# Seven-product block multiply: a second schedule in `seven` that keeps the shared products in PSUM banks

A Trainium2 kernel in Tile, reviewed for correctness before it was run.

## The reference

~~~python
import math
import jax, jax.numpy as jnp
from jax import lax
import numpy as np
D_MODEL = 2048
BATCH = 1
SEQ = 256
DEPTH = 1
D_MIX = D_MODEL
D_LRU = D_MIX // 2
D_SC = D_MIX - D_LRU
N_LRU_HEADS = 8
LRU_HEAD_DIM = D_LRU // N_LRU_HEADS
N_SC_HEADS = 8
LRU_CONV_WIDTH = 4
SC_CONV_WIDTH = 3
LRU_C = 8.0
D_FF = 5632
FFN_RESIDUAL_SCALE = 0.5
NORM_EPS = 1e-6
D_IN_PROJ = 2 * D_LRU + 3 * D_SC
kernel_name = "hawk_shortconv_macaron_hybrid"
def rms_norm(x, gain):
    xf = x.astype(jnp.float32)
    var = jnp.mean(xf * xf, axis=-1, keepdims=True)
    return (xf * lax.rsqrt(var + NORM_EPS) * gain.astype(jnp.float32)).astype(x.dtype)
def swiglu_ffn(x, w_gate, w_up, w_down):
    return (jax.nn.silu(x @ w_gate) * (x @ w_up)) @ w_down
def causal_depthwise_conv(x, w):
    K = w.shape[0]
    S = x.shape[1]
    xp = jnp.pad(x, ((0, 0), (K - 1, 0), (0, 0)))
    y = xp[:, 0:S] * w[0]
    for k in range(1, K):
        y = y + xp[:, k:k + S] * w[k]
    return y
def _lru_combine(left, right):
    a_l, b_l = left
    a_r, b_r = right
    return a_l * a_r, a_r * b_l + b_r
def rg_lru(x, w_a, b_a, w_i, b_i, lam):
    Bsz, S, W = x.shape
    xh = x.reshape(Bsz, S, N_LRU_HEADS, LRU_HEAD_DIM)
    r = jax.nn.sigmoid(jnp.einsum('bshi,hij->bshj', xh, w_a) + b_a).reshape(Bsz, S, W)
    i = jax.nn.sigmoid(jnp.einsum('bshi,hij->bshj', xh, w_i) + b_i).reshape(Bsz, S, W)
    log_a = -LRU_C * r.astype(jnp.float32) * jax.nn.softplus(-lam.astype(jnp.float32))
    a = jnp.exp(log_a)
    mult = jnp.sqrt(-jnp.expm1(2.0 * log_a))
    u = mult * (i * x).astype(jnp.float32)
    _, h = lax.associative_scan(_lru_combine, (a, u), axis=1)
    return h.astype(x.dtype)
def setup_inputs(seed: int = 0) -> dict:
    key = jax.random.key(seed)
    ks = jax.random.split(key, 32)
    f32 = jnp.float32
    def normal(k, shape, fan_in):
        return jax.random.normal(k, shape, f32) * (fan_in ** -0.5)
    def gain(k, shape):
        return 1.0 + 0.02 * jax.random.normal(k, shape, f32)
    def small(k, shape):
        return 0.01 * jax.random.normal(k, shape, f32)
    L = DEPTH
    a0 = jax.random.uniform(ks[13], (L, D_LRU), f32, 0.9, 0.999) ** (1.0 / LRU_C)
    lru_lambda = jnp.log(a0) - jnp.log1p(-a0)
    return {
        "x": jax.random.normal(ks[0], (BATCH, SEQ, D_MODEL), f32),
        "ffn1_norm": gain(ks[1], (L, D_MODEL)),
        "ffn1_w_gate": normal(ks[2], (L, D_MODEL, D_FF), D_MODEL),
        "ffn1_w_up": normal(ks[3], (L, D_MODEL, D_FF), D_MODEL),
        "ffn1_w_down": normal(ks[4], (L, D_FF, D_MODEL), D_FF),
        "mix_norm": gain(ks[5], (L, D_MODEL)),
        "w_in": normal(ks[6], (L, D_MODEL, D_IN_PROJ), D_MODEL),
        "lru_conv_w": normal(ks[7], (L, LRU_CONV_WIDTH, D_LRU), LRU_CONV_WIDTH),
        "lru_conv_b": small(ks[8], (L, D_LRU)),
        "lru_w_a": normal(ks[9], (L, N_LRU_HEADS, LRU_HEAD_DIM, LRU_HEAD_DIM), LRU_HEAD_DIM),
        "lru_b_a": small(ks[10], (L, N_LRU_HEADS, LRU_HEAD_DIM)),
        "lru_w_i": normal(ks[11], (L, N_LRU_HEADS, LRU_HEAD_DIM, LRU_HEAD_DIM), LRU_HEAD_DIM),
        "lru_b_i": small(ks[12], (L, N_LRU_HEADS, LRU_HEAD_DIM)),
        "lru_lambda": lru_lambda,
        "sc_conv_w": normal(ks[14], (L, SC_CONV_WIDTH, D_SC), SC_CONV_WIDTH),
        "lru_out_norm": gain(ks[15], (L, D_LRU)),
        "sc_out_norm": gain(ks[16], (L, D_SC)),
        "w_out": normal(ks[17], (L, D_MIX, D_MODEL), D_MIX),
        "ffn2_norm": gain(ks[18], (L, D_MODEL)),
        "ffn2_w_gate": normal(ks[19], (L, D_MODEL, D_FF), D_MODEL),
        "ffn2_w_up": normal(ks[20], (L, D_MODEL, D_FF), D_MODEL),
        "ffn2_w_down": normal(ks[21], (L, D_FF, D_MODEL), D_FF),
        "final_norm": gain(ks[22], (D_MODEL,)),
    }
def reference(x, ffn1_norm, ffn1_w_gate, ffn1_w_up, ffn1_w_down, mix_norm, w_in,
              lru_conv_w, lru_conv_b, lru_w_a, lru_b_a, lru_w_i, lru_b_i, lru_lambda,
              sc_conv_w, lru_out_norm, sc_out_norm, w_out,
              ffn2_norm, ffn2_w_gate, ffn2_w_up, ffn2_w_down, final_norm):
    for l in range(DEPTH):
        x = x + FFN_RESIDUAL_SCALE * swiglu_ffn(rms_norm(x, ffn1_norm[l]),
                                                ffn1_w_gate[l], ffn1_w_up[l], ffn1_w_down[l])
        z = rms_norm(x, mix_norm[l]) @ w_in[l]
        o = 0
        lru_x = z[..., o:o + D_LRU]; o += D_LRU
        lru_gate = z[..., o:o + D_LRU]; o += D_LRU
        sc_b = z[..., o:o + D_SC]; o += D_SC
        sc_c = z[..., o:o + D_SC]; o += D_SC
        sc_x = z[..., o:o + D_SC]
        xc = causal_depthwise_conv(lru_x, lru_conv_w[l]) + lru_conv_b[l]
        h = rg_lru(xc, lru_w_a[l], lru_b_a[l], lru_w_i[l], lru_b_i[l], lru_lambda[l])
        y_lru = h * jax.nn.gelu(lru_gate, approximate=True)
        y_sc = sc_b * causal_depthwise_conv(sc_c * sc_x, sc_conv_w[l])
        y = jnp.concatenate([rms_norm(y_lru, lru_out_norm[l]),
                             rms_norm(y_sc, sc_out_norm[l])], axis=-1)
        x = x + y @ w_out[l]
        x = x + FFN_RESIDUAL_SCALE * swiglu_ffn(rms_norm(x, ffn2_norm[l]),
                                                ffn2_w_gate[l], ffn2_w_up[l], ffn2_w_down[l])
    return rms_norm(x, final_norm)
_drawn_inputs = setup_inputs
def setup_inputs(seed=0):
    import zlib
    import numpy as np
    out = dict(_drawn_inputs(seed))
    spreads = {}
    factors = {'ffn1_norm': 4.861,
     'lru_b_a': 49.762,
     'lru_b_i': 30.866,
     'lru_out_norm': 109.378,
     'sc_out_norm': 110.947,
     'ffn2_norm': 27.404,
     'final_norm': 22.639}
    for name, (base, spread) in spreads.items():
        noise = np.random.default_rng([zlib.crc32(name.encode()), seed]).standard_normal(out[name].shape)
        drawn = base * np.exp(spread * noise) if base else spread * noise
        out[name] = __import__('jax').numpy.asarray(drawn.astype(out[name].dtype))
    for name, factor in factors.items():
        out[name] = (out[name] * factor).astype(out[name].dtype)
    return out
~~~

## The kernel before

This version passed the check below.

Parts that the change does not touch are left out, as marked.

~~~python
import math
from collections import deque
from contextlib import ExitStack
import concourse.bass as bass
import concourse.tile as tile
from concourse import mybir
from concourse._compat import with_exitstack
from concourse.masks import make_identity
F32 = mybir.dt.float32
F32R = mybir.dt.float32r
AF = mybir.ActivationFunctionType
ALU = mybir.AluOpType
AX = mybir.AxisListType
P = 128
D = 2048
S = 256
FF = 5632
NT = S // P
KD = D // P
KF = FF // P
CW = 512
NC_D = D // CW
UK = 4
NH = 8
EPS = 1e-6
SQRT_FLOOR = 2.0**-114
class Engine:
    pinned = False
    def __init__(self, tc, engine):
        self.tc, self.engine, self.held = tc, engine, False
    def __getattr__(self, name):
        def call(*args, **kwargs):
# ... lines 33 to 36 left out
def hybrid_block(ctx: ExitStack, tc: tile.TileContext, a: dict, out: bass.AP):
    nc = tc.nc
    Engine.pinned = False
    dve, act, pe, sp = (Engine(tc, e) for e in (nc.vector, nc.scalar, nc.tensor, nc.sync))
    sp.held = True
    x = a["x"][0]
    out = out[0]
# ... lines 44 to 50 left out
    def pump(budget):
        owed[0] = min(owed[0], 0.0) + budget
        while pending and owed[0] > 0:
            cost, fn = pending.popleft()
            fn()
            owed[0] -= cost
    const = ctx.enter_context(tc.tile_pool(name="const", bufs=1, side="left"))
    splits = ctx.enter_context(tc.tile_pool(name="splits", bufs=2, side="left"))
    bigs = ctx.enter_context(tc.tile_pool(name="bigs", bufs=10, side="left"))
    stream = ctx.enter_context(tc.tile_pool(name="stream", bufs=1, side="right"))
    raws = ctx.enter_context(tc.tile_pool(name="raws", bufs=3, side="right"))
    work = ctx.enter_context(tc.tile_pool(name="work", bufs=2, side="right"))
    psum = ctx.enter_context(tc.tile_pool(name="psum", bufs=8, space=bass.MemoryType.PSUM))
    def bank(name):
        return psum.tile([P, 512], F32, tag="ps", name=name)
    def f32(ap):
        return ap.bitcast(F32)
    xres = stream.tile([P, NT, D], F32, name="xres")
    def load_x(c, begin=0, end=CW):
        cs = slice(c * CW + begin, c * CW + end)
        sp.dma_start(xres[:, :, cs], x[:, cs].rearrange("(t p) d -> p t d", p=P))
    ident = const.tile([P, P], F32, name="ident")
    make_identity(nc, ident)
    ones = const.tile([P, P], F32, name="ones")
    dve.memset(ones, 1.0)
    early = const.tile([P, 1], F32, name="early")
    act.activation(early, ones[:, :1], AF.Sqrt)
    idle = bank("idle")
    def keep_busy(n):
        for _ in range(n):
            pe.matmul(idle[:, :P], ones, ones, start=True, stop=True)
    pe.held = True
    keep_busy(6)
    vec = {}
    def load_vectors(group, name, engine, after=None):
        n = sum(g[2] for g in group)
        rows = const.tile([n, P], F32, name=f"rows_{name}")
        cols = const.tile([P, n], F32, name=f"cols_{name}")
        at = 0
        if after is not None:
            engine.tensor_copy(rows[:, :1], after[:n, :1])
        for key, ap, k in group:
# ... lines 93 to 102 left out
    first_turn()
    pe.held = False
    turns = []
    def load_more(after):
# ... lines 107 to 134 left out
    def big(name):
        return bigs.tile([P, UK, 2 * S], F32R, tag="big", name=name)
# ... lines 137 to 141 left out
    def load(src, name, pieces=((0, UK),), loaded=None, kept=False):
        if kept and extra[0] is not bigs:
            raw = extra[0].tile([P, UK, CW], F32, tag="kept", name=f"raw_{name}", bufs=2)
        elif kept:
            raw = bigs.tile([P, UK, CW], F32, tag="big", name=f"raw_{name}")
        else:
            raw = raws.tile([P, UK, CW], F32, tag="raw", name=f"raw_{name}")
# ... lines 149 to 153 left out
    def split_tiles(name):
        pool, bufs = splits, 2
        if extra:
            turn_of["split"] += 1
            if turn_of["split"] % 3 == 0:
                if extra[0] is bigs:
                    return [big(f"{part}_{name}") for part in ("hi", "lo")]
                pool, bufs = extra[0], 1
        return [pool.tile([P, UK, CW], F32R, tag=part, name=f"{part}_{name}", bufs=bufs) for part in ("hi", "lo")]
    def low_part(raw, hi, lo):
        dve.tensor_tensor(lo, raw, f32(hi), op=ALU.subtract)
    def blocks(hi, lo):
        return [(hi[:, j, :], lo[:, j, :]) for j in range(UK)]
    def parts_of(raw, name):
        hi, lo = split_tiles(name)
        for h in (slice(0, 2), slice(2, UK)):
            act.copy(hi[:, h, :], raw[:, h, :])
        low_part(raw, hi, lo)
        return blocks(hi, lo)
    def unit(src, name):
        return parts_of(load(src, name), name)
    def stationary(tile, t):
        return [(tile[:, j, t * P : (t + 1) * P], tile[:, j, S + t * P : S + (t + 1) * P]) for j in range(UK)]
    def multiply(targets, blk, apart=False, middle=None, late=None, pieces=(range(UK),), within=None):
        more = dict(skip_group_check=True) if apart else {}
        for js in pieces:
            for i, (ps, st, begin, _) in enumerate(targets):
                if within and js is pieces[-1] and i == len(targets) - 1:
                    within()
                for j in js:
                    pe.matmul(ps, st[j][0], blk[j][0], start=begin and j == 0, stop=False, **more)
                    pe.matmul(ps, st[j][1], blk[j][0], start=False, stop=False, **more)
        if middle:
            middle()
        for i, (ps, st, _, end) in enumerate(targets):
            if late and i == len(targets) - 1:
                late()
            for j in range(UK):
                pe.matmul(ps, st[j][0], blk[j][1], start=False, stop=end and j == UK - 1, **more)
    class Norm:
        def __init__(self, name, gain):
# ... lines 195 to 197 left out
            self.ss = work.tile([P, NT, NC_D], F32, tag="ss", name=f"ss_{name}")
        def squares(self, c, ts=range(NT)):
            for t in ts:
                junk = work.tile([P, CW], F32, tag="junk", name=f"junk_{self.name}_{c}_{t}", bufs=1)
# ... lines 202 to 204 left out
        def transposed(self, k, src, whole):
# ... lines 206 to 210 left out
            parts = [
                lambda: act.activation(hi, pt, AF.Copy, scale=g),
                lambda: dve.scalar_tensor_tensor(lo, pt, g, f32(hi), op0=ALU.mult, op1=ALU.subtract),
            ]
            if self.exact is not None and k < 2 * UK:
                v = self.exact[:, k % UK, k // UK * S : (k // UK + 1) * S]
                parts.append(lambda: act.activation(v, pt, AF.Copy, scale=g))
# ... lines 218 to 224 left out
        def turn_in_steps(self, c, src, whole):
            made = [self.transposed(UK * c + j, [z[:, j * P : (j + 1) * P] for z in src], whole) for j in range(UK)]
            return [lambda i=i: [m[i]() for m in made] for i in range(2)]
        def later(self, c, turn=True):
            if turn:
                defer(1.6, lambda: self.turn(range(4 * c, 4 * c + 4)))
            defer(0.1, lambda: self.squares(c))
        def factor(self):
            tot = work.tile([P, NT], F32, tag="tot", name=f"tot_{self.name}")
            dve.reduce_sum(tot, self.ss, axis=AX.X)
            self.r = inv_sqrt(tot, D, self.name)
        def diagonals(self):
            self.diag = [work.tile([P, P], F32, tag="diag", name=f"diag_{self.name}_{t}") for t in range(NT)]
            for t in range(NT):
                dve.tensor_scalar(self.diag[t], ident, self.r[:, t : t + 1], None, op0=ALU.mult)
        def rows(self):
            pb = bank(f"pb_{self.name}")
            for t in range(NT):
                pe.matmul(pb[:, t * P : (t + 1) * P], ones, self.diag[t], start=True, stop=True)
            self.bc = work.tile([P, S], F32, tag="bc", name=f"bc_{self.name}")
            dve.tensor_copy(self.bc, pb[:, :S])
    def inv_sqrt(tot, n, name, w=NT):
        def t(tag):
            return work.tile([P, w], F32, tag=f"{tag}{w}", name=f"{tag}_{name}")
        v, s, y, q, r = (t(tag) for tag in "vsyqr")
        dve.tensor_scalar(v, tot, 1.0 / n, EPS, op0=ALU.mult, op1=ALU.add)
        act.activation(s, v, AF.Sqrt)
        dve.reciprocal(y, s)
        dve.tensor_tensor(q, y, y, op=ALU.mult)
        dve.scalar_tensor_tensor(q, q, -0.5, v, op0=ALU.mult, op1=ALU.mult)
        dve.scalar_tensor_tensor(r, q, 1.5, y, op0=ALU.add, op1=ALU.mult)
        return r
    def columns(w, c0, xT, name, first=None):
        ps = [bank(f"ps_{name}_{f}") for f in range(4)]
        for u in range(KD // UK):
            blk = unit(w[u * UK * P : (u + 1) * UK * P, c0 : c0 + CW], f"{name}_{u}")
            for part in range(2):
                for j in range(UK):
                    x = xT[u][:, j, :]
                    for f in range(4):
                        wf = blk[j][part][:, f * P : (f + 1) * P]
                        if part == 0:
                            pe.matmul(ps[f], wf, x, start=u == 0 and j == 0, stop=False)
                        else:
                            end = u == KD // UK - 1 and j == UK - 1
                            pe.matmul(ps[f][:, :S], wf, x[:, :S], start=False, stop=end)
            if u == 0 and first:
                first()
            pump(1.9)
        return ps
    def product(w, c, us, y, name, stagger=False, between=None):
        ps = [bank(f"ps_{name}_{t}") for t in range(NT)]
        cs = slice(c * CW, (c + 1) * CW)
        late = []
        for i, u in enumerate(us):
            blk = unit(w[u * UK * P : (u + 1) * UK * P, cs], f"{name}_{u}")
            begin, end = i == 0, i == len(us) - 1
            if stagger and i >= len(us) - 2:
                late.append((u, blk, begin, end))
            else:
                multiply([(ps[t], stationary(y(u), t), begin, end) for t in range(NT)], blk)
            if between:
                between(i)
            pump(1.5)
        for t in range(NT):
            for i, (u, blk, begin, end) in enumerate(late):
                if t < NT - 1:
                    multiply([(ps[t], stationary(y(u), t), begin, end)], blk)
                elif not end:
                    multiply([(ps[t], stationary(y(u), t), begin, i == len(late) - 2)], blk)
                else:
                    for o in (slice(0, CW // 2), slice(CW // 2, CW)):
                        ps.append(bank(f"ps_{name}_last")[:, : CW // 2])
                        multiply([(ps[-1], stationary(y(u), t), True, True)], [(h[:, o], l[:, o]) for h, l in blk])
        return ps
    def seven_of(sf, x0, x1, v, spare, parts, meanwhile=None):
        a11, a12, a21, a22 = v[0, 0], v[0, 1], v[1, 0], v[1, 1]
        parts = dict(zip((4, 5, 6, 2), parts))
        quads = {4: spare, 5: a11, 6: a21, 2: a12}
        sf.update({0: stationary(x0, 0), 1: stationary(x1, 0), 3: stationary(x1, 1)})
        def high(i):
            hi, lo = parts[i]
            act.copy(hi, quads[i])
            sf[i] = [(hi[:, j, :], lo[:, j, :]) for j in range(UK)]
        def low(i):
            hi, lo = parts[i]
            dve.tensor_tensor(lo, quads[i], f32(hi), op=ALU.subtract)
        def two():
            dve.tensor_tensor(a21, a11, a21, op=ALU.subtract)
            dve.tensor_tensor(a11, spare, a11, op=ALU.subtract)
        def last():
            dve.tensor_tensor(a12, a12, a11, op=ALU.subtract)
        dve.tensor_tensor(spare, a21, a22, op=ALU.add)
        high(4)
        if meanwhile:
            meanwhile()
        low(4)
        return two, last, high, low
    def quad(tile):
        return tile.rearrange("p (j c) -> p j c", j=UK)
    def seven(w, rows, cols, sf, xs, name, keep, done, between=None, early=False, own=None, factor=None):
        apart = {}
        if own:
            a, c = (bank(f"ps_{name}_{n}") for n in "ac")
            apart.update({(t, 1): bank(f"ps_{name}_x{t}1") for t in range(NT)})
            d, e = bank(f"ps_{name}_d"), None
            apart.update({(t, 0): bank(f"ps_{name}_x{t}0") for t in range(NT)})
        else:
            a, c, e, d = (bank(f"ps_{name}_{n}") for n in "aced")
        def get(u, n, kept=False):
            src = w[u * UK * P : (u + 1) * UK * P, cols[n] : cols[n] + CW]
            return load(src, f"{name}_{u}{n}", kept=kept)
        (r0, r1), two = rows, len(xs) > 1
        w11, w12 = get(r0, 0, True), get(r0, 1, True)
        b2, w22 = get(xs[0][0], 1), get(r1, 1)
        b3 = get(xs[1][0], 1) if two else None
        a2, w21 = get(xs[0][0], 0), get(r1, 0)
        a3 = get(xs[1][0], 0) if two else None
        def snap(ps, n):
            s = keep(f"{n}_{name}")
            if factor:
                act.activation(s, ps, AF.Copy, scale=factor[n])
            else:
                act.copy(s, ps)
            return s
        def product_of(i, raw, ps, begin=False, end=True, blk=None):
            multiply([(ps, sf[i], begin, end)], blk or parts_of(raw, f"{name}_p{i}"), True)
        def usual(i, raw, n, *targets, first=None):
            blk = first or parts_of(raw, f"{name}_x{i}{n}")
            if own:
                last = i == len(xs) - 1
                targets = [(apart[t, n], t, i == 0, last) for t in range(NT)]
            multiply([(ps, stationary(xs[i][1], t), b, z) for ps, t, b, z in targets], blk, True)
            if own and last:
                for t in range(NT):
                    own(t, n, apart[t, n])
        product_of(0, w11, a, True)
        dve.tensor_tensor(w11, w12, w11, op=ALU.subtract)
        if early:
            between("first sum")
        product_of(4, w11, c, True)
        blk = None
        if early:
            between("second product")
            hi, lo = split_tiles(f"{name}_x01")
            act.copy(hi, b2)
            s1 = snap(a, "s1")
            dve.tensor_tensor(w11, w22, w11, op=ALU.subtract)
            low_part(b2, hi, lo)
            blk = blocks(hi, lo)
        else:
            s1 = snap(a, "s1")
        s5 = snap(c, "s5")
        if between:
            between(0)
        usual(0, b2, 1, (e, 1, True, not two), (c, 0, False, False), first=blk)
        if between:
            between(1)
        if not early:
            dve.tensor_tensor(w11, w22, w11, op=ALU.subtract)
        if between:
            between("sum")
        product_of(5, w11, a)
        blk = blk2 = None
        if early:
            blk = parts_of(b3, f"{name}_x11")
            hi2, lo2 = split_tiles(f"{name}_p2")
            act.copy(hi2, w22)
            blk2 = blocks(hi2, lo2)
        u2 = snap(a, "u2")
        if between:
            between(2)
        if two:
            usual(1, b3, 1, (e, 1, False, True), (c, 0, False, False), first=blk)
        if early:
            between("third sum")
        dve.tensor_tensor(w12, w22, w12, op=ALU.subtract)
        if early:
            low_part(w22, hi2, lo2)
            between("third low")
        product_of(6, w12, a)
        u3 = snap(a, "u3")
        if early:
            between("fifth product")
        done(1, 1, e, [u3, s5])
        product_of(2, w22, c, blk=blk2)
        done(0, 1, c, [u2])
        usual(0, a2, 0, (d, 0, True, False), (a, 1, False, False))
        dve.tensor_tensor(w11, w21, w11, op=ALU.subtract)
        product_of(3, w11, a, end=own is not None or not two)
        if early:
            between("sixth product")
        if two:
            usual(1, a3, 0, (a, 1, False, True), (d, 0, False, False))
        done(1, 0, a, [])
        product_of(1, w21, d, own is not None)
        done(0, 0, d, [s1])
    def ffn(tag, norm, after, opening=False):
        with tc.tile_pool(name=f"ffn{tag}", bufs=1, side="left") as fp:
            more_from(fp)
            wg, wu, wd = (a[f"ffn{tag}_w_{s}"][0] for s in ("gate", "up", "down"))
            def keep(name, dt=F32):
                return fp.tile([P, CW], dt, tag="keep", name=name, bufs=13)
            hidden = {}
            turned = {}
            waiting = []
            def turn_hidden(u, t, h, again):
                if u not in hidden:
                    hidden[u] = big(f"h{tag}_{u}")
                pt = bank(f"ph{tag}_{u}_{t}")
                for j in range(UK):
                    pe.transpose(pt[:, j * P : (j + 1) * P], h[:, j * P : (j + 1) * P], ident)
                pt = pt.rearrange("p (j c) -> p j c", j=UK)
                hi = hidden[u][:, :, t * P : (t + 1) * P]
                lo = hidden[u][:, :, S + t * P : S + (t + 1) * P]
                act.copy(hi, pt)
                dve.tensor_tensor(lo, pt, f32(hi), op=ALU.subtract)
                if again:
                    act.copy(quad(h), pt)
                    turned[u, t] = quad(h)
            def settle():
                while waiting:
                    turn_hidden(*waiting.pop(0))
            units, vs, sf, xn = {}, {}, {}, {}
            def scaled(c):
                xn[c] = [keep(f"xn{tag}_{c}_{t}") for t in range(NT)]
                for t in range(NT):
                    r = norm.r[:, t : t + 1]
                    act.activation(xn[c][t], xres[:, t, c * CW : (c + 1) * CW], AF.Copy, scale=r)
            def turn_scaled(c):
                units[c] = big(f"x{tag}_{c}")
                return norm.turn_in_steps(c, xn[c], units[c])
            def turn_both(c):
                for part in turn_scaled(c):
                    part()
            def scale_banks(m, engine):
                for t in range(NT):
                    r = norm.r[:, t : t + 1]
                    if engine is act:
                        act.activation(ps[m, t], ps[m, t], AF.Copy, scale=r)
                    else:
                        dve.tensor_scalar(ps[m, t], ps[m, t], r, None, op0=ALU.mult)
            def room(u):
                for t in range(NT):
                    vs[t, u] = quad(keep(f"v{tag}_{u}_{t}"))
            def plain(u):
                x = f32(norm.xT[u])
                room(u)
                for t in range(NT):
                    dve.tensor_tensor(
                        vs[t, u], x[:, :, t * P : (t + 1) * P], x[:, :, S + t * P : S + (t + 1) * P], op=ALU.add
                    )
# ... lines 477 to 480 left out
            def split(u):
                units[u] = big(f"x{tag}_{u}")
                for t in range(NT):
                    if (u, t) == (0, 1):
                        continue
                    hi, lo = (units[u][:, :, o + t * P : o + (t + 1) * P] for o in (0, S))
                    act.copy(hi, vs[t, u])
                    dve.tensor_tensor(lo, vs[t, u], f32(hi), op=ALU.subtract)
            def normalise(u):
                scale(u)
                split(u)
            def sums(meanwhile=None):
                if not left:
                    pair = [big(f"xs{tag}_{i}") for i in range(2)]
                    halves = [(b[:, :, o : o + P], b[:, :, o + P : o + S]) for b in pair for o in (0, S)]
                    spare = quad(keep(f"spare{tag}"))
                    left.append(seven_of(sf, units[0], units[1], vs, spare, halves, meanwhile))
                else:
                    two, last, high, low = left.pop()
                    two()
                    for i in (5, 6):
                        high(i)
# ... lines 503 to 519 left out
            def joint(u, m, blk, *more):
                x = norm.xT[u] if u < 2 else units[u]
                multiply([(ps[m, t], stationary(x, t), u == 0, u % 2 == 1) for t in range(NT)], blk, True, *more)
            def begin():
                raw, parts = {}, {}
# ... lines 525 to 529 left out
                def high(u, m, pieces=ends):
                    for i, e in pieces:
                        act.copy(parts[u, m][0][:, i:e, :], raw[u, m][:, i:e, :])
                def low(u, m, pieces=((0, UK),)):
                    for i, e in pieces:
# ... lines 535 to 540 left out
                def products(j):
                    hi, lo = blocks(*parts[0, "g"])[j]
                    for w, n in ((hi, 2), (lo, 1)):
                        for t in range(NT):
                            for i, y in enumerate(stationary(norm.xT[0], t)[j][:n]):
                                pe.matmul(ps["g", t], y, w, start=(j, i) == (0, 0) and w is hi, stop=False, skip_group_check=True)
                quarters = tuple((j, j + 1) for j in range(UK))
                fetch(0, "g", quarters, lambda i: load_x(0, 2 * P) if i == 1 else None)
# ... lines 549 to 620 left out
            if opening:
                Engine.pinned = True
                begin()
            else:
# ... lines 625 to 632 left out
            def first_hidden():
                for t in range(NT):
                    sg = keep(f"sg{tag}_0_{t}")
                    act.activation(sg, ps["g", t], AF.Silu)
                    dve.tensor_tensor(sg, ps["u", t], sg, op=ALU.mult)
                    waiting.append((0, t, sg, False))
                if opening:
                    load_more(sg)
            if not opening:
                first_hidden()
            def down(last):
# ... lines 644 to 664 left out
                for c in (0, 3):
                    end = last and tag == 2 and c == NC_D - 1
                    ps = product(
                        wd, c, us[:-2] + [n, m], hidden.get, f"d{tag}_{m}_{c}", end,
                        (lambda i: settle()) if c == 0 else None,
                    )
                    Engine.pinned = end
                    if end:
                        finish(c, ps)
                    else:
                        for t in range(NT):
                            update(c, t, ps[t])
                    if c == 0:
                        sh = {}
                        two, last_sum, high, low = seven_of(
                            sh, hidden[m], hidden[n],
                            {(t, i): turned[u, t] for t in range(NT) for i, u in ((0, m), (1, n))},
                            quad(keep(f"hspare{tag}_{m}")),
                            [[quad(keep(f"hs{tag}_{m}_{i}_{z}", F32R)) for z in range(2)] for i in range(4)],
                        )
                        two()
                        high(5)
                        low(5)
                        def others(i):
                            if i == "sum":
                                high(6)
                                low(6)
# ... lines 692 to 695 left out
                        def add(t, b, ps, tiles):
                            got[t, b] = [ps] + tiles
                            if (0, b) in got and (1, b) in got:
                                for i in range(NT):
                                    update(2 - b, i, *got[i, b])
                        if tag == 1 and m == 5:
                            prepare()
                        seven(
# ... lines 704 to 708 left out
            for s in range(5):
                cs = (CW + 2 * s * CW, 2 * CW + 2 * s * CW)
                sg = {}
                def total(ps, tiles):
                    for p in tiles[1:]:
                        dve.tensor_tensor(tiles[0], tiles[0], p, op=ALU.add)
                    if not tiles:
                        return ps
                    dve.tensor_tensor(tiles[0], ps, tiles[0], op=ALU.add)
# ... lines 718 to 727 left out
                def meanwhile(i):
                    if opening and s == 0:
                        two, last, high, low = left[0]
                        if i == "first sum":
                            two()
                        elif i == "second product":
                            for k in (5, 6):
                                high(k)
                                low(k)
                        elif i == "third sum":
                            last()
                            high(2)
                        elif i == "third low":
                            low(2)
                        elif i == "fifth product":
                            Engine.pinned = False
                        elif i == "sixth product":
                            first_hidden()
                    elif i == 1:
                        settle()
                    elif s == 0 and i == 0:
                        sums()
                seven(wg, (0, 1), cs, sf, xs, f"g{tag}_{s}", keep, gate, meanwhile, opening and s == 0)
                sp.held = False
                seven(
                    wu, (0, 1), cs, sf, xs, f"u{tag}_{s}", keep, up,
                    (lambda i: settle() if i == 1 else None) if opening and s == 0 else None,
                )
                if s % 2 == 0:
                    down(s == 4)
            extra.clear()
    def small(name):
        return const.tile([P, NH], F32, name=name)
# ... lines 761 to 783 left out
    def to_mixer(c, t):
        if t == 0:
            if c == 0:
                held["nm"] = Norm("nm", vec["mix_norm"])
                held["nm"].exact = bigs.tile([P, UK, 2 * S], F32, tag="big", name="xv")
        else:
            held["nm"].later(c)
    ffn(1, n1, to_mixer, True)
    nm = held["nm"]
    acc = const.tile([P, 2, S], F32, name="acc")
    yT, yv = [], []
    with tc.tile_pool(name="mixer", bufs=1, side="left") as mp, tc.tile_pool(name="mixw", bufs=2, side="left") as mw:
        wgate = {}
        def gate_weights(key, src):
            raw = raws.tile([P, NH, P], F32, tag="raw", name=f"rawgate_{key}")
            nc.sync.dma_start(raw, src.rearrange("h i j -> i h j"))
            both = bigs.tile([P, 2, NH, P], F32R, tag="big", name=f"gate_{key}")
            hi, lo = both[:, 0], both[:, 1]
            act.copy(hi, raw)
            dve.tensor_tensor(lo, raw, f32(hi), op=ALU.subtract)
            wgate[key] = (hi, lo)
        w_in = a["w_in"][0]
        cw, scw = vec["lru_conv_w"], vec["sc_conv_w"]
        zx, gv, hs, vs, ds, ts, cc, ys, yh, xcs = ({} for _ in range(10))
        def tmp(tag, name, w=S, dt=F32, bufs=2):
            return mw.tile([P, w], dt, tag=tag, name=f"{tag}_{name}", bufs=bufs)
        def halves(ps, name):
            b = tmp("half", name, bufs=4)
            act.copy(b, ps[:, S:])
            return b
        def conv_lru(q):
# ... lines 815 to 823 left out
        def gates(q):
            xc = xcs.pop(q)
            xs = tmp("xs", q, 2 * S, F32R)
            act.copy(xs[:, :S], xc)
            dve.tensor_tensor(xs[:, S:], xc, f32(xs[:, :S]), op=ALU.subtract)
            th = {}
            for g, hb in (("a", hba), ("i", hbi)):
                hi, lo = wgate[g]
                pg = bank(f"pgate_{g}_{q}")
                pe.matmul(pg[:, :S], hi[:, q, :], xs[:, :S], start=True, stop=False)
                pe.matmul(pg[:, :S], hi[:, q, :], xs[:, S:], start=False, stop=False)
                pe.matmul(pg[:, :S], lo[:, q, :], xs[:, :S], start=False, stop=True)
                th[g] = tmp(f"th{g}", q, bufs=1)
                act.activation(th[g], pg[:, :S], AF.Tanh, bias=hb[:, q : q + 1], scale=0.5)
            T = hs[q]
# ... lines 839 to 846 left out
        def inverse(half):
# ... lines 848 to 850 left out
            dve.scalar_tensor_tensor(e, T, 1.0, d, op0=ALU.add, op1=ALU.mult)
            dve.scalar_tensor_tensor(d, e, 2.0, d, op0=ALU.subtract, op1=ALU.mult)
            dve.tensor_scalar(T, T, SQRT_FLOOR, None, op0=ALU.max)
            act.activation(T, T, AF.Sqrt)
# ... lines 855 to 863 left out
        def finish(y, k, gain, grp, first):
# ... lines 865 to 873 left out
            if grp == 0:
                if not yv:
                    yv.append(bigs.tile([P, UK, 2 * S], F32, tag="big", name="yv"))
                u = k // UK
                act.activation(yv[0][:, k % UK, u * S : (u + 1) * S], y, AF.Copy, scale=gain)
            dve.scalar_tensor_tensor(lo, y, gain, f32(hi), op0=ALU.mult, op1=ALU.subtract)
        def gelu(q):
            g = gv.pop(q)
# ... lines 882 to 929 left out
        def operands():
            pair = [big(f"xis_{i}") for i in range(2)]
            parts = [(b[:, :, o : o + P], b[:, :, o + P : o + S]) for b in pair for o in (0, S)]
            spare = quad(tmp("xs", "spare", 2 * S, F32R).bitcast(F32))
            two, last, high, low = seven_of(si, nm.xT[0], nm.xT[1], quads, spare, parts)
            def part(i):
                high(i)
                low(i)
            two()
            part(5)
            part(6)
            last()
            part(2)
        def sc_c(between):
            r2 = work.tile([P, NT], F32, tag="r2", name="r2")
            dve.tensor_tensor(r2, nm.r, nm.r, op=ALU.mult)
            rt = [r2[:, t : t + 1] for t in range(NT)]
            room = [tmp(tag, "snap", 4 * S, bufs=1) for tag in "vd"]
            free = [b[:, o : o + CW] for b in room for o in (0, CW)]
            z = {}
            def turn(n):
                for f in range(0, 4, 2):
# ... lines 952 to 956 left out
                    for i in range(2):
                        q = 4 * (1 - n) + f + i
                        c = tmp("cc", q, S + 2, bufs=8)
                        nc.gpsimd.memset(c[:, :2], 0.0)
                        act.copy(c[:, 2:], pt[:, i * S : (i + 1) * S])
                        cc[q] = c
            def done(t, n, ps, tiles):
                for p in tiles[1:]:
                    dve.tensor_tensor(tiles[0], tiles[0], p, op=ALU.add)
# ... lines 966 to 976 left out
            seven(
                w_in, (0, 1), (c0 + CW, c0), si, [(u, nm.xT[u]) for u in (2, 3)], "in_c", lambda name: free.pop(0), done,
                lambda i: between() if i == 1 else None,
                factor={"s1": rt[0], "s5": rt[1], "u2": rt[0], "u3": rt[1]},
            )
            extra.clear()
# ... lines 983 to 991 left out
        def sc_b(ps, half):
            if any(4 * half + f not in ys for f in range(4)):
                flush()
            for f in range(4):
# ... lines 996 to 1029 left out
        for g in range(2):
# ... lines 1031 to 1034 left out
            for t in range(NT):
                pe.matmul(pst[:, t : t + 1], acc[:, g, t * P : (t + 1) * P], ones[:, :1], start=True, stop=True)
            tot = work.tile([P, NT], F32, tag="tot", name=f"tot_y{g}")
            dve.tensor_copy(tot, pst[:, :NT])
# ... lines 1039 to 1042 left out
    with tc.tile_pool(name="outs", bufs=1, side="left") as op:
        more_from(op)
        def snapshot(name):
            return op.tile([P, CW], F32, tag="snap", name=name, bufs=4)
# ... lines 1047 to 1050 left out
        spare = quad(op.tile([P, CW], F32, name="yspare"))
        two, last_sum, high, low = seven_of(so, yT[0], yT[1], quads, spare, halves_of)
        def part(i):
            high(i)
            low(i)
        steps = {
            (0, 0): [two, lambda: part(5)], (0, 1): [lambda: part(6)],
            (1, 0): [last_sum, lambda: part(2)], (1, 1): [],
        }
        for g in range(2):
            ps = product(
                w_out, 3, (2 * g, 2 * g + 1), yT.__getitem__, f"o3_{g}",
                between=lambda i: [fn() for fn in steps[g, i]],
            )
            for t in range(NT):
                add(3, t, g, ps[t])
        n2.later(3, False)
        flush()
        left = {1: 4, 2: 4}
        def added(c):
            left[c] -= 1
            if not left[c]:
                n2.later(c, c < 2)
        def done(t, n, ps, tiles):
            add(2 - n, t, 0, *([] if ps is None else [ps]), *tiles)
            added(2 - n)
        def own(t, n, ps):
            add(2 - n, t, 1, ps)
            added(2 - n)
        seven(
            w_out, (0, 1), (2 * CW, CW), so, [(u, yT[u]) for u in (2, 3)], "o_q", snapshot, done, own=own
        )
        extra.clear()
    fss = const.tile([P, NT, NC_D], F32, name="fss")
    ov = out.rearrange("(t p) d -> p t d", p=P)
    gains = []
    def last(c, t):
        if c == 0 and t == 0:
            held["fin"] = bigs.tile([P, D], F32, tag="big", name="fin")
# ... lines 1090 to 1094 left out
        junk = work.tile([P, CW], F32, tag="junk", name=f"junk_f_{c}_{t}", bufs=1)
        act.activation(junk, xr, AF.Square, accum_out=part)
        def single(tag):
            return work.tile([P, 1], F32, tag=tag, name=f"{tag}_{t}")
# ... lines 1099 to 1110 left out
    def close(t, y3, h, n):
        fin, w = held["fin"], CW // n
        def single(tag):
            return work.tile([P, 1], F32, tag=tag, name=f"{tag}_{t}_{h}")
        o = slice(D - CW + h * w, D - CW + (h + 1) * w)
        part = single("part")
        junk = work.tile([P, CW], F32, tag="junk", name=f"junk_f_{t}_{h}", bufs=1)
# ... lines 1118 to 1131 left out
        dve.scalar_tensor_tensor(r, q, -3.0, y, op0=ALU.add, op1=ALU.mult)
        for engine, begin, end in ((dve, 0, 256), (dve, 256, 896), (act, 896, 1536), (dve, 1536, 2048)):
            o = slice(begin, end)
            xo = xres[:, t, o] if begin < D - CW else y3
            if engine is act:
                act.activation(xo, xo, AF.Copy, scale=r)
            else:
# ... lines 1139 to 1141 left out
_INS = [
# ... lines 1143 to 1147 left out
def kernel(**inputs):
# ... lines 1149 to 1152 left out
    from concourse.bass_utils import run_bass_kernel_spmd as _run
    nc = _bacc.Bacc("TRN2", target_bir_lowering=False, num_devices=1, dynamic_dma_scratch_size=2048)
    arrays, args = {}, {}
    for name in _INS:
        v = _np.ascontiguousarray(inputs[name])
        arrays[f"in_{name}_dram"] = v
        args[name] = nc.dram_tensor(
            f"in_{name}_dram", v.shape, _mybir.dt.from_np(v.dtype), kind="ExternalInput"
        ).ap()
    o = nc.dram_tensor("out_0_dram", (1, S, D), F32, kind="ExternalOutput").ap()
# ... lines 1163 to 1167 left out
~~~

## The change

For calls of `seven` that are neither `early` nor `own`, a new schedule avoids the SBUF snapshots `s1` and `s5`. Product 4 is formed in bank `e` and product 0 in bank `a`. ScalarE copies them bank to bank into `c` and `d`, and later matmuls accumulate on those copies. Two SBUF tiles and the additions that consumed them disappear, and the weight sums are reordered so that `w12` and `w11` are still updated in place.

~~~diff
--- before.py
+++ after.py
@@ -346,8 +346,9 @@
                 act.activation(s, ps, AF.Copy, scale=factor[n])
             else:
                 act.copy(s, ps)
             return s
+        ahead = not early and own is None
         def product_of(i, raw, ps, begin=False, end=True, blk=None):
             multiply([(ps, sf[i], begin, end)], blk or parts_of(raw, f"{name}_p{i}"), True)
         def usual(i, raw, n, *targets, first=None):
             blk = first or parts_of(raw, f"{name}_x{i}{n}")
@@ -357,8 +358,43 @@
             multiply([(ps, stationary(xs[i][1], t), b, z) for ps, t, b, z in targets], blk, True)
             if own and last:
                 for t in range(NT):
                     own(t, n, apart[t, n])
+        if ahead:
+            dve.tensor_tensor(w12, w12, w11, op=ALU.subtract)
+            product_of(4, w12, e, True)
+            act.copy(c, e)
+            product_of(0, w11, a, True)
+            act.copy(d, a)
+            if between:
+                between(0)
+            usual(0, b2, 1, (e, 1, False, not two), (c, 0, False, False))
+            if between:
+                between(1)
+            dve.tensor_tensor(w12, w22, w12, op=ALU.subtract)
+            if between:
+                between("sum")
+            product_of(5, w12, a)
+            u2 = snap(a, "u2")
+            if between:
+                between(2)
+            if two:
+                usual(1, b3, 1, (e, 1, False, True), (c, 0, False, False))
+            dve.tensor_tensor(w11, w12, w11, op=ALU.subtract)
+            product_of(6, w11, a)
+            u3 = snap(a, "u3")
+            done(1, 1, e, [u3])
+            product_of(2, w22, c)
+            done(0, 1, c, [u2])
+            usual(0, a2, 0, (d, 0, False, False), (a, 1, False, False))
+            dve.tensor_tensor(w12, w21, w12, op=ALU.subtract)
+            product_of(3, w12, a, end=not two)
+            if two:
+                usual(1, a3, 0, (a, 1, False, True), (d, 0, False, False))
+            done(1, 0, a, [])
+            product_of(1, w21, d)
+            done(0, 0, d, [])
+            return
         product_of(0, w11, a, True)
         dve.tensor_tensor(w11, w12, w11, op=ALU.subtract)
         if early:
             between("first sum")
~~~

## The check

The check is the build for the chip, then a run in the instruction-level simulator with its race detector on. The run must end, and the outputs must be finite and agree with the reference within bounds. The ways it can end:

A. it passes
B. a data race: two accesses to the same memory (SBUF, PSUM or DRAM) that nothing orders, a PSUM bank conflict among them
C. a semaphore race: a wait that different increments can meet, or an increment or clear that is not ordered with a wait and can change what the wait sees
D. deadlock or hang: instructions wait on each other for ever, whether the build finds the cycle, the simulator stops, or the run times out
E. NaN or inf turns up in an output or on the way
F. wrong values: finite, but they differ from the reference by more than the check allows
G. a read of memory that was never written or still holds another tile's data, or an access out of bounds
H. the build refuses the kernel: no space, an operand or instruction that the hardware rules do not allow, or a check of the builder such as low-precision accumulation
I. the chip stops the program with an error

## The review, before the run

**Coverage.** `ahead = not early and own is None` selects every gate and up call except the opening gate call, the `down` calls, and `in_c`. The opening call and `o_q` keep the old path.

**Algebra.** It matches the old schedule.
- `w12` becomes T1 = w12−w11 for product 4, then T2 = w22−T1 for product 5.
- `w11` becomes T2−w11 = w22−w12 for product 6, and `w12` becomes w21−T2 for product 3.
- `e` holds P4, which replaces adding `s5`. `c` needs P4 plus the `b2`/`b3` terms and P2. `d` needs P0 plus the `a2`/`a3` terms and P1.
- The rounding difference is at fp32 level.

**Operands.** `sf[4]` and `sf[0]` exist before the call. `between(0)`, `between("sum")` and `between(2)` still precede products 5, 6 and 2.

**SBUF hazards.** Each in-place update of `w11` or `w12` follows the `parts_of` that read it, on tracked tiles. Load order is unchanged, and the three `raws` slots are released in a workable order.

**Callbacks.** `done(0, 0, d, [])` has an empty list, a form the old `done(1, 0, a, [])` already used. `total` has `if not tiles: return ps`. In `in_c`, `u2` and `u3` keep their factors, while P0 and P4 now stay unscaled inside `ps`, which `done` must scale anyway.

**Legality.** `act.copy(c, e)` is fp32 from PSUM to PSUM on ScalarE, which is permitted. Matmul and copy touch tracked tiles, so bank conflicts are ordered.

**Bank count.** `d` is now live from the start, so `seven` holds four banks at `between(1)` where it held three. `settle` adds a short-lived `pt`. If `in_c` is entered with four `columns` banks open, the total is eight. That fits if `between` evacuates them before asking for another bank. This is a small slot risk, and the mixer lines are not shown.

**Least trusted: the seeds in `c` and `d`.** No matmul with `start=True` ever writes either tile. `c` is written by `act.copy(c, e)` and then by `usual(0, b2, 1, (e, 1, False, not two), (c, 0, False, False))`. `d` is written by `act.copy(d, a)` and then by `(d, 0, False, False)`.

The Trainium skill's PSUM page says that ScalarE writes neither set nor clear the written bits. A matmul without the first flag adds where the bit is set and overwrites where it is clear. It gives zero as the only safe seed on trn2. The seed therefore survives only where the slot's previous tenant left the bits set.

Previous tenants differ, because all banks share the tag `ps` with 8 slots.
- A full 512-column product leaves every bit set, and the seed is added to.
- `turn_hidden` puts four 128-column transposes into one bank. If each carries the first flag, as is usual for a transpose, each clears the bits of the whole 2 KiB bank and sets only its own columns. Columns 384–511 end set and 0–383 end clear.
- `rows` leaves only columns 128–255 set, by the same rule.

If `c` inherits a `turn_hidden` bank, the first `b2` matmul overwrites columns 0–383 and P4 vanishes there. In `d`, P0 vanishes. Later matmuls then add to the wrong base.

Each ffn makes 22 hidden transpose banks (11 units × 2), interleaved with the sevens by `settle`. Some `c` or `d` will very likely land on one.

`scale_banks` is no precedent. It rescales a bank in place after that same tile's matmuls set its bits.

Nothing flags this. `multiply(..., True)` passes `skip_group_check=True`, and the copy fully writes `c` and `d`, so no stale or NaN read occurs. The loss is finite and is a whole product over many columns, far beyond rounding.

A safe form would start the groups on the PE: either repeat the product into `c`/`d`, or pass the seed through an identity matmul with `start=True`. Keeping `s1` and `s5` as SBUF addends also works.

Chances: A 13%, B 2%, C 1%, D 5%, E 1%, F 74%, G 2%, H 2%, I 0%.

Forecast: F

## The result

The version gave wrong values.

~~~text
output 0 (1, 256, 2048): relative error 8.056e-01 (under 2e-2 is asked for); farthest at (0, 82, 567): -122.73365783691406 for 21.927492141723633
~~~

## Why

**The fault.** Two PSUM banks are seeded by ScalarE and then used as accumulators by matmuls that never open a group. The seeds are `act.copy(c, e)` and `act.copy(d, a)`. The next writes are `usual(0, b2, 1, (e, 1, False, not two), (c, 0, False, False))` and `usual(0, a2, 0, (d, 0, False, False), (a, 1, False, False))`. In each, the third field of the target is `begin`. `multiply` turns it into `start=begin and j == 0`, so no matmul on `c` or `d` in the new branch has `start=True`.

The PSUM page of the Trainium skill states the rule. Writes by ScalarE leave the written bits alone, and a matmul without the first flag adds where the bit is set and overwrites where it is clear. The bits `c` and `d` meet are therefore those left by the slot's earlier tenants, and all banks share the tag `ps`.

Some tenants leave part of a bank clear. In `rows`, `pe.matmul(pb[:, t * P : (t + 1) * P], ones, self.diag[t], start=True, stop=True)` runs twice. The second start clears the whole bank and sets only columns 128–255. In `gates`, `pg[:, :S]` starts over 256 columns and leaves the other 256 clear.

**The arithmetic.** Write P0, P4 and so on for the products. Where a bit is clear, the first high-part matmul of `usual` replaces the seed, and later ones add to the result.
- `c` should hold P4 + x·b2 + x·b3 + P2, and loses P4.
- `d` should hold P0 + x·a2 + x·a3 + P1, and loses P0.

A whole product is gone, but the numbers stay finite. That fits an error of `8.056e-01` with no NaN.

**Position.** `done(0, 1, c, [u2])` and `done(0, 0, d, [])` both belong to t = 0, tokens 0–127. The farthest element, `(0, 82, 567)`, lies there. This agrees with the explanation but does not prove it.

**What is unrelated.** The weight sums are right. `w12` becomes w12−w11, then w22 minus that, then w21 minus that. `w11` becomes w22−w12 up to rounding. `e` and `a` are opened by `product_of(4, w12, e, True)` and `product_of(0, w11, a, True)`, so they are sound.

**Repair (not run).** No repair is shown. One that keeps the schedule lets the PE write both seeds, with the two copies removed:
- `multiply([(e, sf[4], True, True), (c, sf[4], True, False)], parts_of(w12, f"{name}_p4"), True)`
- `multiply([(a, sf[0], True, True), (d, sf[0], True, False)], parts_of(w11, f"{name}_p0"), True)`

This costs twelve more matmuls for each seed and leaves every `done` call unchanged. It removes the cause, because `c` and `d` then open with `start=True`.

Going back to snapshots needs more care. `s5` would now be added to `c` at t = 0, while `in_c` scales it by `rt[1]`. Setting `ahead` to false brings back the schedule that passed.

**Not settled.** The message does not tell which calls lost a seed, in which columns, or whether `c`, `d` or both were hit. The flags that `pe.transpose` issues are not shown. Several callbacks are left out, so a second fault there is not excluded.

## On a chip

Yes: by the Trainium skill's PSUM page, a chip's ScalarE writes do not set the bits either, a matmul overwrites where they are clear, and no error is raised. The bits outlive a kernel, so in a bank that no matmul of this kernel had yet started, what is lost would depend on what ran before; no chip run is shown.

## The review in hindsight

The forecast was right. The step that decided it was to look for a `start=True` on every new accumulator: "No matmul with `start=True` ever writes either tile." The review then asked what bits the slot's last tenant leaves, and saw that `skip_group_check=True` and a full copy keep the failure finite and unreported.

One flaw is in the weight of the argument. It leans on `turn_hidden`, "If each carries the first flag", and that flag is not visible in the code. `rows` was named only in passing and `gates` not at all, yet both print `start=True` on part of a bank.

The review could also have said where the damage begins: `c` and `d` feed only t = 0, so tokens 0–127 are hit first.

## What to carry to other kernels

When a change moves a partial sum into PSUM by an engine copy, look for a matmul with the start flag that wrote the same columns of that tile before the copy; a start after the copy overwrites the seed. If there is none, the copy survives only where earlier matmuls left the written bits set, so a non-zero seed is unsafe on trn2. Where banks are shared through one tag, look for tenants that start over part of a bank, because each start clears the bits of the whole bank on the quadrants it writes. Write the seed with a PE matmul that has the start flag, or keep it in SBUF and add it after evacuation.
